# Retuned schedule: kept gate/up weight sums, late gate/up buffer sets, and the seven-product units and tail of the second down projection

A Trainium2 kernel in raw Bass, reviewed for correctness before it was run.

## The reference

~~~python
import math
import jax, jax.numpy as jnp
from jax import lax
import numpy as np
D_MODEL = 2048
BATCH = 1
SEQ = 256
DEPTH = 2
CHUNK = 64
N_MIXERS = 4
HEAD_DIM = 128
MIX_HEADS = D_MODEL // HEAD_DIM
DIFF_QK_DIM = HEAD_DIM // 2
Q_BLOCK = 128
N_BUCKETS = 32
BUCKET_MAX_DIST = 128
GMLP_WIDTH = D_MODEL
GMLP_BLOCK = 128
GMLP_GROUPS = MIX_HEADS
SWA_WINDOW = 128
SWA_WINDOW_CHUNKS = SWA_WINDOW // CHUNK
SWA_KV_HEADS = MIX_HEADS // 4
SSM_WIDTH = D_MODEL // 2
SSM_GROUP = 16
SSM_GROUPS = SSM_WIDTH // SSM_GROUP
SSM_STATE = 64
MEM_LEN = 256
MEM_HEADS = 4
MEM_WIDTH = MEM_HEADS * HEAD_DIM
FFN_HIDDEN = ((8 * D_MODEL // 3 + 255) // 256) * 256
A_PROJ = 2 * MIX_HEADS * 2 * DIFF_QK_DIM + MIX_HEADS * HEAD_DIM
A_OUT = MIX_HEADS * HEAD_DIM
B_PROJ = 2 * GMLP_WIDTH
B_OUT = GMLP_WIDTH
C_PROJ = (MIX_HEADS + 2 * SWA_KV_HEADS) * HEAD_DIM
C_OUT = MIX_HEADS * HEAD_DIM
D_PROJ = SSM_WIDTH
D_OUT = SSM_WIDTH
EPS = 1e-6
kernel_name = 'hybrid_chunk_causal_trunk'
def rms_norm(x, g):
    xf = x.astype(jnp.float32)
    y = xf * lax.rsqrt(jnp.mean(xf * xf, axis=-1, keepdims=True) + EPS)
    return (y * g.astype(jnp.float32)).astype(x.dtype)
def t5_bucket(rel):
    half = N_BUCKETS // 2
    max_exact = half // 2
    n = jnp.abs(rel)
    large = max_exact + (jnp.log(jnp.maximum(n, 1).astype(jnp.float32) / max_exact)
                         / math.log(BUCKET_MAX_DIST / max_exact) * (half - max_exact)).astype(jnp.int32)
    large = jnp.minimum(large, half - 1)
    return jnp.where(rel > 0, half, 0) + jnp.where(n < max_exact, n, large)
def diff_attention(p, rel_bias, q_g, k_g, lq1, lk1, lq2, lk2, subln_g, lambda_init):
    B_, S_, _ = p.shape
    H, dq, dv = MIX_HEADS, DIFF_QK_DIM, HEAD_DIM
    f32 = jnp.float32
    q, k, v = jnp.split(p, [H * 2 * dq, 2 * H * 2 * dq], axis=-1)
    q = rms_norm(q.reshape(B_, S_, H, 2, dq), q_g) * dq ** -0.5
    k = rms_norm(k.reshape(B_, S_, H, 2, dq), k_g)
    q = q.transpose(3, 0, 2, 1, 4)
    k = k.transpose(3, 0, 2, 1, 4)
    v = v.reshape(B_, S_, H, dv).transpose(0, 2, 1, 3).astype(f32)
    lam = (jnp.exp(jnp.sum(lq1.astype(f32) * lk1.astype(f32)))
           - jnp.exp(jnp.sum(lq2.astype(f32) * lk2.astype(f32))) + lambda_init)
    kpos = jnp.arange(S_)
    def block(start):
        qb = lax.dynamic_slice_in_dim(q, start, Q_BLOCK, axis=3)
        qpos = start + jnp.arange(Q_BLOCK)
        bias = rel_bias[t5_bucket(kpos[None, :] - qpos[:, None])]
        bias = bias.transpose(2, 0, 1).astype(f32)
        allowed = (kpos[None, :] // CHUNK) <= (qpos[:, None] // CHUNK)
        s = jnp.einsum('ibhqd,ibhkd->ibhqk', qb, k).astype(f32) + bias
        s = jnp.where(allowed, s, -jnp.inf)
        pr = jax.nn.softmax(s, axis=-1)
        attn = pr[0] - lam * pr[1]
        return jnp.einsum('bhqk,bhkd->bhqd', attn, v)
    o = lax.map(block, jnp.arange(0, S_, Q_BLOCK))
    o = o.transpose(1, 0, 3, 2, 4).reshape(B_, S_, H, dv)
    o = rms_norm(o, subln_g) * (1.0 - lambda_init)
    return o.reshape(B_, S_, H * dv).astype(p.dtype)
def spatial_gating_mlp(p, ln_g, ln_b, w_s, b_s):
    B_, S_, _ = p.shape
    f32 = jnp.float32
    z = jax.nn.gelu(p, approximate=False)
    u, v = jnp.split(z, 2, axis=-1)
    vf = v.astype(f32)
    mu = jnp.mean(vf, axis=-1, keepdims=True)
    var = jnp.mean(jnp.square(vf - mu), axis=-1, keepdims=True)
    vn = (vf - mu) * lax.rsqrt(var + EPS) * ln_g.astype(f32) + ln_b.astype(f32)
    cg = GMLP_WIDTH // GMLP_GROUPS
    vn = vn.reshape(B_, S_ // GMLP_BLOCK, GMLP_BLOCK, GMLP_GROUPS, cg)
    pos = jnp.arange(GMLP_BLOCK)
    mask = (pos[None, :] // CHUNK) <= (pos[:, None] // CHUNK)
    ws = jnp.where(mask, w_s, 0).astype(f32)
    mixed = jnp.einsum('gij,bnjgc->bnigc', ws, vn) + b_s.T.astype(f32)[:, :, None]
    return (u.astype(f32) * mixed.reshape(B_, S_, GMLP_WIDTH)).astype(p.dtype)
def _shift_chunks(t, s):
    if s == 0:
        return t
    return jnp.concatenate([jnp.zeros_like(t[:, :s]), t[:, :-s]], axis=1)
def sliding_window_attention(p, rel_bias, q_g, k_g, sinks):
    B_, S_, _ = p.shape
    H, KVH, D = MIX_HEADS, SWA_KV_HEADS, HEAD_DIM
    G = H // KVH
    NC = S_ // CHUNK
    W = SWA_WINDOW_CHUNKS
    f32 = jnp.float32
    q, k, v = jnp.split(p, [H * D, (H + KVH) * D], axis=-1)
    q = rms_norm(q.reshape(B_, NC, CHUNK, KVH, G, D), q_g) * D ** -0.5
    k = rms_norm(k.reshape(B_, NC, CHUNK, KVH, D), k_g)
    v = v.reshape(B_, NC, CHUNK, KVH, D)
    kw = jnp.concatenate([_shift_chunks(k, s) for s in range(W - 1, -1, -1)], axis=2)
    vw = jnp.concatenate([_shift_chunks(v, s) for s in range(W - 1, -1, -1)], axis=2).astype(f32)
    qi = jnp.arange(CHUNK)[:, None]
    kj = jnp.arange(W * CHUNK)[None, :]
    bias = rel_bias[t5_bucket(kj - (W - 1) * CHUNK - qi)]
    bias = bias.transpose(2, 0, 1).reshape(KVH, G, CHUNK, W * CHUNK).astype(f32)
    shift = (W - 1) - kj // CHUNK
    valid = (jnp.arange(NC)[:, None] >= shift)[None, :, None, None, None, :]
    s = jnp.einsum('bnqkgd,bnjkd->bnkgqj', q, kw).astype(f32) + bias
    s = jnp.where(valid, s, -jnp.inf)
    sink = sinks.astype(f32).reshape(KVH, G)[None, None, :, :, None, None]
    m = jnp.maximum(jnp.max(s, axis=-1, keepdims=True), sink)
    e = jnp.exp(s - m)
    pr = e / (jnp.sum(e, axis=-1, keepdims=True) + jnp.exp(sink - m))
    o = jnp.einsum('bnkgqj,bnjkd->bnqkgd', pr, vw)
    return o.reshape(B_, S_, H * D).astype(p.dtype)
def _complex_affine_combine(e1, e2):
    a1r, a1i, b1r, b1i = e1
    a2r, a2i, b2r, b2i = e2
    return (a1r * a2r - a1i * a2i,
            a1r * a2i + a1i * a2r,
            a2r * b1r - a2i * b1i + b2r,
            a2r * b1i + a2i * b1r + b2i)
def s5_ssm(u, lam_re, lam_im, log_dt, b_re, b_im, c_re, c_im, d_skip, glu_w, glu_b):
    B_, S_, _ = u.shape
    f32 = jnp.float32
    uf = u.astype(f32).reshape(B_, S_, SSM_GROUPS, SSM_GROUP)
    lr, li = lam_re.astype(f32), lam_im.astype(f32)
    dt = jnp.exp(log_dt.astype(f32))[:, None]
    mag = jnp.exp(lr * dt)
    a_re, a_im = mag * jnp.cos(li * dt), mag * jnp.sin(li * dt)
    den = lr * lr + li * li
    f_re = ((a_re - 1.0) * lr + a_im * li) / den
    f_im = (a_im * lr - (a_re - 1.0) * li) / den
    br, bi = b_re.astype(f32), b_im.astype(f32)
    bb_re = f_re[..., None] * br - f_im[..., None] * bi
    bb_im = f_re[..., None] * bi + f_im[..., None] * br
    bu_re = jnp.einsum('bsgc,gpc->bsgp', uf, bb_re)
    bu_im = jnp.einsum('bsgc,gpc->bsgp', uf, bb_im)
    elems = (jnp.broadcast_to(a_re, bu_re.shape), jnp.broadcast_to(a_im, bu_re.shape), bu_re, bu_im)
    _, _, h_re, h_im = lax.associative_scan(_complex_affine_combine, elems, axis=1)
    y = (jnp.einsum('bsgp,gcp->bsgc', h_re, c_re.astype(f32))
         - jnp.einsum('bsgp,gcp->bsgc', h_im, c_im.astype(f32))
         + d_skip.astype(f32) * uf)
    y = jax.nn.gelu(y.reshape(B_, S_, SSM_WIDTH), approximate=False)
    g = y @ glu_w.astype(f32) + glu_b.astype(f32)
    out = g[..., :SSM_WIDTH] * jax.nn.sigmoid(g[..., SSM_WIDTH:])
    return out.astype(u.dtype)
def memory_attention(xq, mem_n, w_kv, q_g, k_g):
    B_, S_, _ = xq.shape
    M = mem_n.shape[1]
    f32 = jnp.float32
    q = rms_norm(xq.reshape(B_, S_, MEM_HEADS, HEAD_DIM), q_g) * HEAD_DIM ** -0.5
    k, v = jnp.split(mem_n @ w_kv, 2, axis=-1)
    k = rms_norm(k.reshape(B_, M, MEM_HEADS, HEAD_DIM), k_g)
    v = v.reshape(B_, M, MEM_HEADS, HEAD_DIM).astype(f32)
    s = jnp.einsum('bshd,bmhd->bhsm', q, k).astype(f32)
    pr = jax.nn.softmax(s, axis=-1)
    o = jnp.einsum('bhsm,bmhd->bshd', pr, v)
    return o.reshape(B_, S_, MEM_WIDTH).astype(xq.dtype)
def swiglu(h, w_gate, w_up, w_down):
    return (jax.nn.silu(h @ w_gate) * (h @ w_up)) @ w_down
def setup_inputs(seed: int = 0) -> dict:
    key = jax.random.key(seed)
    ks = iter(jax.random.split(key, 64))
    f32 = jnp.float32
    def nrm(shape, scale):
        return jax.random.normal(next(ks), shape, f32) * scale
    def gain(shape):
        return 1.0 + nrm(shape, 0.02)
    nA, nB, nC, nD = (len(range(m, DEPTH, N_MIXERS)) for m in range(N_MIXERS))
    L = DEPTH
    d = D_MODEL
    inp = {}
    inp['x'] = nrm((BATCH, SEQ, d), 1.0)
    inp['mem'] = nrm((BATCH, MEM_LEN, d), 1.0)
    inp['rel_bias'] = nrm((N_BUCKETS, MIX_HEADS), 0.5)
    inp['norm_mix_g'] = gain((L, d))
    inp['norm_mem_g'] = gain((L, d))
    inp['norm_ffn_g'] = gain((L, d))
    inp['mem_w_kv'] = nrm((L, d, 2 * MEM_WIDTH), d ** -0.5)
    inp['mem_q_norm_g'] = gain((L, HEAD_DIM))
    inp['mem_k_norm_g'] = gain((L, HEAD_DIM))
    inp['ffn_w_gate'] = nrm((L, d, FFN_HIDDEN), d ** -0.5)
    inp['ffn_w_up'] = nrm((L, d, FFN_HIDDEN), d ** -0.5)
    inp['ffn_w_down'] = nrm((L, FFN_HIDDEN, d), FFN_HIDDEN ** -0.5)
    inp['a_w_in'] = nrm((nA, d, A_PROJ + MEM_WIDTH), d ** -0.5)
    inp['a_w_out'] = nrm((nA, A_OUT + MEM_WIDTH, d), (A_OUT + MEM_WIDTH) ** -0.5)
    inp['a_q_norm_g'] = gain((nA, DIFF_QK_DIM))
    inp['a_k_norm_g'] = gain((nA, DIFF_QK_DIM))
    inp['a_lambda_q1'] = nrm((nA, DIFF_QK_DIM), 0.1)
    inp['a_lambda_k1'] = nrm((nA, DIFF_QK_DIM), 0.1)
    inp['a_lambda_q2'] = nrm((nA, DIFF_QK_DIM), 0.1)
    inp['a_lambda_k2'] = nrm((nA, DIFF_QK_DIM), 0.1)
    inp['a_subln_g'] = gain((nA, HEAD_DIM))
    inp['b_w_in'] = nrm((nB, d, B_PROJ + MEM_WIDTH), d ** -0.5)
    inp['b_w_out'] = nrm((nB, B_OUT + MEM_WIDTH, d), (B_OUT + MEM_WIDTH) ** -0.5)
    inp['b_ln_g'] = gain((nB, GMLP_WIDTH))
    inp['b_ln_b'] = nrm((nB, GMLP_WIDTH), 0.02)
    inp['b_w_s'] = nrm((nB, GMLP_GROUPS, GMLP_BLOCK, GMLP_BLOCK), GMLP_BLOCK ** -0.5)
    inp['b_b_s'] = 1.0 + nrm((nB, GMLP_GROUPS, GMLP_BLOCK), 0.1)
    inp['c_w_in'] = nrm((nC, d, C_PROJ + MEM_WIDTH), d ** -0.5)
    inp['c_w_out'] = nrm((nC, C_OUT + MEM_WIDTH, d), (C_OUT + MEM_WIDTH) ** -0.5)
    inp['c_q_norm_g'] = gain((nC, HEAD_DIM))
    inp['c_k_norm_g'] = gain((nC, HEAD_DIM))
    inp['c_sinks'] = nrm((nC, MIX_HEADS), 0.5)
    inp['d_w_in'] = nrm((nD, d, D_PROJ + MEM_WIDTH), d ** -0.5)
    inp['d_w_out'] = nrm((nD, D_OUT + MEM_WIDTH, d), (D_OUT + MEM_WIDTH) ** -0.5)
    inp['d_lambda_re'] = -0.5 + nrm((nD, SSM_GROUPS, SSM_STATE), 0.01)
    inp['d_lambda_im'] = (math.pi * jnp.arange(SSM_STATE, dtype=f32))[None, None, :] + nrm((nD, SSM_GROUPS, SSM_STATE), 0.01)
    inp['d_log_dt'] = jax.random.uniform(next(ks), (nD, SSM_GROUPS), f32, math.log(1e-3), math.log(1e-1))
    inp['d_B_re'] = nrm((nD, SSM_GROUPS, SSM_STATE, SSM_GROUP), (2 * SSM_GROUP) ** -0.5)
    inp['d_B_im'] = nrm((nD, SSM_GROUPS, SSM_STATE, SSM_GROUP), (2 * SSM_GROUP) ** -0.5)
    inp['d_C_re'] = nrm((nD, SSM_GROUPS, SSM_GROUP, SSM_STATE), 0.5)
    inp['d_C_im'] = nrm((nD, SSM_GROUPS, SSM_GROUP, SSM_STATE), 0.5)
    inp['d_D'] = nrm((nD, SSM_GROUPS, SSM_GROUP), 1.0)
    inp['d_glu_w'] = nrm((nD, SSM_WIDTH, 2 * SSM_WIDTH), SSM_WIDTH ** -0.5)
    inp['d_glu_b'] = nrm((nD, 2 * SSM_WIDTH), 0.02)
    return inp
def reference(x, mem, rel_bias,
              norm_mix_g, norm_mem_g, norm_ffn_g, mem_w_kv, mem_q_norm_g, mem_k_norm_g,
              ffn_w_gate, ffn_w_up, ffn_w_down,
              a_w_in, a_w_out, a_q_norm_g, a_k_norm_g, a_lambda_q1, a_lambda_k1, a_lambda_q2, a_lambda_k2, a_subln_g,
              b_w_in, b_w_out, b_ln_g, b_ln_b, b_w_s, b_b_s,
              c_w_in, c_w_out, c_q_norm_g, c_k_norm_g, c_sinks,
              d_w_in, d_w_out, d_lambda_re, d_lambda_im, d_log_dt, d_B_re, d_B_im, d_C_re, d_C_im, d_D, d_glu_w, d_glu_b):
    for i in range(DEPTH):
        m, j = i % N_MIXERS, i // N_MIXERS
        h = rms_norm(x, norm_mix_g[i])
        mem_n = rms_norm(mem, norm_mem_g[i])
        if m == 0:
            p = h @ a_w_in[j]
            lambda_init = 0.8 - 0.6 * math.exp(-0.3 * i)
            tok = diff_attention(p[..., :A_PROJ], rel_bias, a_q_norm_g[j], a_k_norm_g[j],
                                 a_lambda_q1[j], a_lambda_k1[j], a_lambda_q2[j], a_lambda_k2[j],
                                 a_subln_g[j], lambda_init)
            xq, w_out = p[..., A_PROJ:], a_w_out[j]
        elif m == 1:
            p = h @ b_w_in[j]
            tok = spatial_gating_mlp(p[..., :B_PROJ], b_ln_g[j], b_ln_b[j], b_w_s[j], b_b_s[j])
            xq, w_out = p[..., B_PROJ:], b_w_out[j]
        elif m == 2:
            p = h @ c_w_in[j]
            tok = sliding_window_attention(p[..., :C_PROJ], rel_bias, c_q_norm_g[j], c_k_norm_g[j], c_sinks[j])
            xq, w_out = p[..., C_PROJ:], c_w_out[j]
        else:
            p = h @ d_w_in[j]
            tok = s5_ssm(p[..., :D_PROJ], d_lambda_re[j], d_lambda_im[j], d_log_dt[j], d_B_re[j], d_B_im[j],
                         d_C_re[j], d_C_im[j], d_D[j], d_glu_w[j], d_glu_b[j])
            xq, w_out = p[..., D_PROJ:], d_w_out[j]
        cross = memory_attention(xq, mem_n, mem_w_kv[i], mem_q_norm_g[i], mem_k_norm_g[i])
        x = x + jnp.concatenate([tok, cross], axis=-1) @ w_out
        x = x + swiglu(rms_norm(x, norm_ffn_g[i]), ffn_w_gate[i], ffn_w_up[i], ffn_w_down[i])
    return x
_drawn_inputs = setup_inputs
def setup_inputs(seed=0):
    import zlib
    import numpy as np
    out = dict(_drawn_inputs(seed))
    spreads = {}
    factors = {'norm_mem_g': 8.0,
     'norm_ffn_g': 3.141,
     'mem_q_norm_g': 8.0,
     'mem_k_norm_g': 8.0,
     'a_q_norm_g': 4.082,
     'a_k_norm_g': 4.202,
     'a_subln_g': 4.044,
     'b_ln_g': 8.0,
     'b_ln_b': 8.0}
    for name, (base, spread) in spreads.items():
        noise = np.random.default_rng([zlib.crc32(name.encode()), seed]).standard_normal(out[name].shape)
        drawn = base * np.exp(spread * noise) if base else spread * noise
        out[name] = __import__('jax').numpy.asarray(drawn.astype(out[name].dtype))
    for name, factor in factors.items():
        out[name] = (out[name] * factor).astype(out[name].dtype)
    return out
~~~

## The kernel before

This version passed the check below.

Parts that the change does not touch are left out, as marked.

~~~python
import collections
import math
from contextlib import ExitStack
import numpy as np
import concourse.bass as bass
from concourse import mybir
F32 = mybir.dt.float32
F32R = mybir.dt.float32r
ALU = mybir.AluOpType
ACT = mybir.ActivationFunctionType
AX = mybir.AxisListType
P = 128
D = 2048
SEQ = 256
TOK = SEQ // P
MEM = 256
BLOCK = 512
KT = D // P
HEADS = 16
HD = 128
QK = 64
MEM_HEADS = 4
FFN = 5632
FT = FFN // P
OT = (D + MEM_HEADS * HD) // P
CHUNK_KT = 2
RING = 4
QT = D // BLOCK
HPB = BLOCK // HD
CHUNK = 64
BUCKETS = 32
MAX_DIST = 128
EPS = 1e-6
LAMBDA_INIT = 0.8 - 0.6 * math.exp(-0.3 * 0)
MASKED = -1e38
REL = 3 * P
IN_CHUNKS = KT // CHUNK_KT
OUT_CHUNKS = OT // CHUNK_KT
DOWN_CHUNKS = FT // CHUNK_KT
PAIRS = FFN // BLOCK
A_XQ = 3 * QT
B_XQ = 2 * QT
ROW_MEM, ROW_MIX, ROW_FFN = 0, 2 * KT, 4 * KT
ROW_MEM_Q, ROW_MEM_K = 6 * KT, 6 * KT + 2
ROW_AQ, ROW_AK, ROW_SUBLN = 6 * KT + 4, 6 * KT + 5, 6 * KT + 6
ROW_BS = 6 * KT + 7
ROWS = ROW_BS + HEADS
N_MEM, N_MIX0, N_FFN0, N_MIX1, N_LN, N_FFN1 = range(6)
A_BLOCKS = [("cross", 0, A_XQ)]
for group in range(QT):
    A_BLOCKS += [("keys", group, QT + group), ("queries", group, group), ("values", group, 2 * QT + group)]
B_BLOCKS = ([("cross", 1, B_XQ)] + [("spatial", j, QT + j) for j in range(QT)]
            + [("gated", j, j) for j in range(QT)])
OUT_ORDER = (0, 1, 2, 3, 8, 9, 4, 5, 6, 7)
OUT_EARLY = 8
OUT_SPARE = 6
TAIL_CHUNKS = ([(b, c) for b in range(2) for c in range(OUT_SPARE)]
               + [(b, c) for b in range(2) for c in range(OUT_SPARE, OUT_EARLY)])
END_CHUNKS = ([(2, c) for c in range(OUT_SPARE)] + [(b, c) for b in range(2) for c in range(OUT_EARLY, len(OUT_ORDER))]
              + [(2, c) for c in range(OUT_SPARE, len(OUT_ORDER))])
END_NORM, END_APPLY, END_TRANSPOSE = 0, 1, 4
END_SUM = (END_CHUNKS.index((1, OUT_EARLY)), END_CHUNKS.index((2, OUT_SPARE)))
END_SUM_T = (END_SUM[1] + 1, END_SUM[1] + 3)
AHEAD = 3
HOOK = 4
KEYS_HOOK = 5
CROSS_HOOK = 7
class Plan:
    def __init__(self, units, sevens=(), tail=0, kept=None):
        self.units, self.sevens, self.kept = units, sevens, kept
        self.seq = [(u, g) for u in range(units - tail) for g in range(2)]
        self.seq += [(u, g) for g in range(2) for u in range(units - tail, units)]
        self.first = tuple(2 * u for u in sevens)
        self.second = tuple(2 * u + 1 for u in sevens)
        self.after = tuple(2 * u + 2 for u in sevens)
GATE_UP_FIRST, GATE_UP_LAST = Plan(IN_CHUNKS, (4, 6)), Plan(IN_CHUNKS, (2, 4, 6))
GATE_UP_EARLY, GATE_UP_LATE = Plan(IN_CHUNKS, (2, 3, 4, 6), kept=2), Plan(IN_CHUNKS, (2, 3, 4, 6), kept=3)
LATE = (FT - 4 * HPB) // HPB + 1
LATE_SETS = {PAIRS - 2: (0, 2, 0), PAIRS - 1: (2, 2, 2)}
SPILL, FETCH = (1, 3, 5, 7), (1, 3, 5, 7)
GATE_UP_PARTS = tuple(u // 2 for u in GATE_UP_LAST.sevens)
KEPT_PAIRS = [range(1, last + 1) for last in (9, 8)]
KEPT = [(layer, pair) for layer in range(2) for pair in KEPT_PAIRS[layer]]
KEPT_AT = ((-1, 12, 21, 30, 39, 49, 58, 67, 76, 85, 97), (18, 27, 37, 47, 57, 66))
assert len(KEPT) == sum(len(steps) for steps in KEPT_AT)
KEPT_SUM, KEPT_HIGH, KEPT_LOW = 0, 1, 2
KEPT_LOADS, KEPT_STORES_HIGH, KEPT_STORES_LOW = (2, 3), (8, 9), (10, 11)
KEPT_FETCHES = (-2, -1, 1, 2, 4, 5, 7, 8)
MIXER_LOADS = (12, 25, 33)
SPILL_AGAIN = (5, 6, 7, 8)
X_AGAIN = (KEPT_AT[0][-1] + 12 + 3, KEPT_AT[1][-1] + 12 + 3)
def plan_of(layer, pair):
    if pair == 0:
        return GATE_UP_FIRST
    if pair in KEPT_PAIRS[layer]:
        return GATE_UP_EARLY if pair < LATE else GATE_UP_LATE
    return GATE_UP_LAST
def kept_step(layer, at, after):
    if at - after not in KEPT_AT[layer]:
        return None
    return KEPT_AT[layer].index(at - after) + layer * len(KEPT_AT[0])
MIX_PLACE = {2: 2, 4: 0, 6: 1, 3: 3}
MIX_ORDER = ((2, 4, 3, 6), (2, 4, 6))
MIX_SPLIT = ((4, 3, 6, 2), (4, 6, 2))
OUT_EXTRA = (9, 10, 11)
MIX_EXTRA, MIX_AGAIN = 3, 1
GATE_HOOK = 3
PAIR_CHUNKS = 2 * IN_CHUNKS
TAIL_UNITS = 4
DOWN = (Plan(DOWN_CHUNKS, (4, 6, 8, 11, 13, 15, 18, 20)), Plan(DOWN_CHUNKS, (5, 7, 10, 12, 15, 17), TAIL_UNITS))
OUT = (Plan(OUT_CHUNKS, (5, 8)), Plan(OUT_CHUNKS, (5, 8)))
OUT_MADE = ((1, 1), (2, 2))
OUT_MAKE, OUT_HIGH, OUT_LOW = 4, 3, 2
OUT_HOOKS = (3, 5)
MIX_MAKE, MIX_HIGH, MIX_LOW = 6, 5, 4
GATE_UP_HIGH, GATE_UP_LOW = ((1, 3, 6, 8), (4, 7, 9)), ((2, 4, 7, 9), (5, 8, 10))
DOWN_NEXT = 7
DOWN_DONE = 2 * DOWN_CHUNKS - TAIL_UNITS
DOWN_DONE_T = DOWN_DONE + 2
APPLY = 2
PIECES = KT // CHUNK_KT
WARMING = (5, 5)
CATCH_UP = (6, 7)
CROSS_UNITS = [(2 * pair, t) for t in range(TOK) for pair in range(MEM_HEADS // 2)]
DIFF_PARTS = ((1, 0, 2 * P), (0, 2 * P, P))
DIFF_WIDTH = 3 * P
DIFF_TILES = ((1, 0), (1, 1), (0, 0))
GROUP_UNITS = HPB
FIRST_UNIT = {"cross 0": 0, "diff": len(CROSS_UNITS), "cross 1": len(CROSS_UNITS) + HEADS}
DIFF_HOOKS = (3, 6, 4)
def unit_steps(at, count, every, transpose_at, output_at):
    def unit(offset):
        n = (at - offset) // every
        return n if (at - offset) % every == 0 and 0 <= n < count else None
    return unit(0), unit(transpose_at), unit(output_at)
def diff_steps(at):
    return unit_steps(at, GROUP_UNITS, 6, 5, 6)
def tail_steps(at):
    return unit_steps(at, GROUP_UNITS, 4, 3, 4)
def cross_steps(at):
    return unit_steps(at, len(CROSS_UNITS), 4, 2, 3)
def t5_bucket(rel):
    half = BUCKETS // 2
    exact = half // 2
    n = np.abs(rel)
    x = np.log(np.maximum(n, 1).astype(np.float32) / np.float32(exact))
    large = exact + (x / np.float32(math.log(MAX_DIST / exact)) * np.float32(half - exact)).astype(np.int32)
    large = np.minimum(large, half - 1)
    return np.where(rel > 0, half, 0) + np.where(n < exact, n, large)
def bucket_runs():
    b = t5_bucket(np.arange(REL - 1) - (2 * P - 1))
    runs, start = [], 0
    for r in range(1, REL):
        if r == REL - 1 or b[r] != b[start]:
            runs.append((int(b[start]), start, r))
            start = r
    return runs
class Tally:
    def __init__(self):
        self.n = collections.Counter()
    def add(self, name, by=1):
        self.n[name] += by
    def at(self, name, more=0):
        return self.n[name] + more
def trunk(nc, x, mem, rel_bias, norm_mix_g, norm_mem_g, norm_ffn_g, mem_w_kv, mem_q_norm_g,
          mem_k_norm_g, ffn_w_gate, ffn_w_up, ffn_w_down, a_w_in, a_w_out, a_q_norm_g, a_k_norm_g,
          a_lambda_q1, a_lambda_k1, a_lambda_q2, a_lambda_k2, a_subln_g, b_w_in, b_w_out, b_ln_g,
          b_ln_b, b_w_s, b_b_s, out):
    ctx = ExitStack()
    with ctx:
        sem = lambda name: ctx.enter_context(nc.semaphore(name))
        sb = lambda name, shape, dt=F32: ctx.enter_context(nc.sbuf_tensor(name, shape, dt))
        guest = ExitStack()
        x_hi = guest.enter_context(nc.sbuf_tensor("x_hi", [P, 4, BLOCK], F32R))
        x_lo = guest.enter_context(nc.sbuf_tensor("x_lo", [P, 4, BLOCK], F32R))
        guest.close()
        guest.enter_context(nc.sbuf_tensor("kept_x", [P, 4, BLOCK], F32))
        x_raw = guest.enter_context(nc.sbuf_tensor("x_raw", [P, 4, BLOCK], F32))
        guest.close()
        kept_raw = guest.enter_context(nc.sbuf_tensor("kept_raw", [P, 4, BLOCK], F32))
        guest.close()
        x_res = sb("x_res", [P, TOK, D])
        raw = sb("raw", [P, RING, CHUNK_KT, BLOCK])
        w_hi = sb("w_hi", [P, RING, CHUNK_KT, BLOCK], F32R)
        w_lo = sb("w_lo", [P, RING, CHUNK_KT, BLOCK], F32R)
        partial = guest.enter_context(nc.sbuf_tensor("partial", [P, 2 * TOK, BLOCK], F32))
        mix_hi = guest.enter_context(nc.sbuf_tensor("mix_hi", [P, 2, 4, P], F32R))
        mix_lo = guest.enter_context(nc.sbuf_tensor("mix_lo", [P, 2, 4, P], F32R))
        guest.close()
        guest.enter_context(nc.sbuf_tensor("kept_d", [P, 2 * TOK * BLOCK + 2 * 4 * P], F32))
        mix_raw = guest.enter_context(nc.sbuf_tensor("mix_raw", [P, 2, 4, P], F32))
        guest.close()
        side = sb("side", [P, TOK, D])
        guest.enter_context(nc.sbuf_tensor("kept_k", [P, 4, P], F32))
        mix_raw2 = guest.enter_context(nc.sbuf_tensor("mix_raw2", [P, 4, P], F32))
        guest.close()
        mix_hi2 = guest.enter_context(nc.sbuf_tensor("mix_hi2", [P, 4, P], F32R))
        mix_lo2 = guest.enter_context(nc.sbuf_tensor("mix_lo2", [P, 4, P], F32R))
        guest.close()
        mem_kT = sb("mem_kT", [P, 2, MEM_HEADS, MEM])
        mix_hi3 = guest.enter_context(nc.sbuf_tensor("mix_hi3", [P, 4, P], F32R))
        mix_lo3 = guest.enter_context(nc.sbuf_tensor("mix_lo3", [P, 4, P], F32R))
        guest.close()
        guest.enter_context(nc.sbuf_tensor("kept_m", [P, 4, P], F32))
        mix_raw3 = guest.enter_context(nc.sbuf_tensor("mix_raw3", [P, 4, P], F32))
        guest.close()
        mem_v = sb("mem_v", [P, 2, TOK, BLOCK])
        y = sb("y", [P, TOK, BLOCK])
        ident = sb("ident", [P, P])
        cols = sb("cols", [P, ROWS])
        rstd = sb("rstd", [P, 6, TOK])
        ssq = sb("ssq", [P, TOK, QT])
        ss = sb("ss", [P, 16])
        r2 = sb("r2", [P, 16])
        halves = sb("halves", [P, 16])
        pow_in = sb("pow_in", [P, 2, 16])
        pow_out = sb("pow_out", [P, 2, 16])
        lam = sb("lam", [P, 8])
        stat = sb("stat", [P, 2, 16])
        cross_sum = sb("cross_sum", [P, TOK, MEM_HEADS])
        bn = sb("bn", [P, TOK, QT, 6])
        mv = sb("mv", [P, TOK, 2])
        guest.enter_context(nc.sbuf_tensor("kept_h", [P, KT, SEQ], F32))
        down_raw = [guest.enter_context(nc.sbuf_tensor(f"down_raw{i}", [P, 4, BLOCK], F32)) for i in range(2)]
        guest.close()
        mem_raw = guest.enter_context(nc.sbuf_tensor("mem_raw", [P, KT, SEQ], F32))
        guest.close()
        hT_hi = sb("hT_hi", [P, KT, SEQ], F32R)
        hT_lo = sb("hT_lo", [P, KT, SEQ], F32R)
        tenant = ExitStack()
        tsb = lambda name, shape: tenant.enter_context(nc.sbuf_tensor(name, shape, F32))
        between = 2 * (FT - OT) * SEQ
        tsb("kept_a", [P, OT, SEQ])
        kT = tsb("kT", [P, 2, HPB, SEQ])
        qT = tsb("qT", [P, 2, HPB, SEQ])
        e_buf = tsb("e_buf", [P, 2, 2, SEQ])
        at_T = tsb("at_T", [P, 2, HPB * P])
        v_a = tsb("v_a", [P, 2, TOK, BLOCK])
        xq_a = tsb("xq_a", [P, MEM_HEADS, SEQ])
        tenant.close()
        tsb("kept_b", [P, OT, SEQ])
        v_b = tsb("v_b", [P, TOK, D])
        tsb("attention_b", [P, 2 * HPB, SEQ])
        xq_b = tsb("xq_b", [P, MEM_HEADS, SEQ])
        ws_raw = tsb("ws_raw", [P, HEADS, P])
        ws_T = tsb("ws_T", [P, HEADS, P])
        u_b = tsb("u_b", [P, TOK, BLOCK])
        assert (TOK * D + 3 * HPB * SEQ + 2 * HEADS * P + TOK * BLOCK) <= between
        tenant.close()
        tsb("kept_c", [P, FT + KT, SEQ])
        table = tsb("table", [P, P])
        lam_in = tsb("lam_in", [P, 4, QK])
        biasT = tsb("biasT", [HEADS, BUCKETS])
        rel_row = tsb("rel_row", [HEADS, REL])
        tenant.close()
        used_raw = tsb("used_raw", [P, 4, BLOCK])
        tenant.close()
        tsb("kept_f", [P, OT, SEQ])
        out_hi, out_lo = [], []
        for i in (1, 0):
            out_hi.insert(0, tenant.enter_context(nc.sbuf_tensor(f"out_hi{i}", [P, 4, BLOCK], F32R)))
            out_lo.insert(0, tenant.enter_context(nc.sbuf_tensor(f"out_lo{i}", [P, 4, BLOCK], F32R)))
        tenant.close()
        tsb("kept_g", [P, OT, SEQ])
        out_raw = []
        for i in (1, 0):
            tsb(f"kept_o{i}", [P, 4, BLOCK])
            out_raw.insert(0, tsb(f"out_raw{i}", [P, 4, BLOCK]))
        tenant.close()
        tsb("kept_e", [P, FT - 4 * HPB, SEQ])
        sum_raw = [tsb(f"sum_raw{i}", [P, 4, BLOCK]) for i in (1, 0)][::-1]
        tenant.close()
        aT_lo = sb("aT_lo", [P, FT, SEQ], F32R)
        aT_hi = sb("aT_hi", [P, FT, SEQ], F32R)
        def four_tiles(tensor, k):
            return tensor[:, k:k + 2 * HPB, :].rearrange("p (s a) q -> p s (a q)", a=2)
        gate_up_sums = [(four_tiles(aT_hi, k), four_tiles(aT_lo, k), sum_raw[i])
                        for i, k in enumerate((FT - 2 * HPB, FT - 4 * HPB))]
        gate_up_sums.append((x_hi[:, :, :], x_lo[:, :, :], x_raw))
        mixes_at = [(mix_hi[:, i], mix_lo[:, i], mix_raw[:, i]) for i in range(2)]
        mixes_at.append((mix_hi2[:, :, :], mix_lo2[:, :, :], mix_raw2[:, :, :]))
        mixes_at.append((mix_hi3[:, :, :], mix_lo3[:, :, :], mix_raw3[:, :, :]))
        def buffers(layer, pair):
            if pair == 0:
                return [gate_up_sums[1], gate_up_sums[0]]
            plan = plan_of(layer, pair)
            if plan.kept is None:
                return [gate_up_sums[i] for i in LATE_SETS[pair]]
            made = iter([gate_up_sums[(pair + i) % 2 if pair < LATE else 0] for i in range(len(plan.sevens) - 1)])
            return [gate_up_sums[2] if u == plan.kept else next(made) for u in plan.sevens]
        def uses_since(weights, history):
            if weights[2] in history:
                return history[::-1].index(weights[2])
            return len(history)
        in_stream = [(four_tiles(hT_hi, k), four_tiles(hT_lo, k), down_raw[i]) for i, k in enumerate((0, KT // 2))]
        in_hidden = (four_tiles(aT_hi, 0), four_tiles(aT_lo, 0), used_raw)
        down_sums = [[(in_stream[1], other)[i % 2] for i in range(len(plan.sevens))]
                     for plan, other in zip(DOWN, (in_stream[0], in_hidden))]
        out_sums = [(out_hi[i][:, :, :], out_lo[i][:, :, :], out_raw[i]) for i in range(2)]
        out_sets = [[out_sums[i % 2] for i in range(len(plan.sevens))] for plan in OUT]
        raw_tiles = raw[:, :, :, :].rearrange("p r a n -> p (r a) n")
        oT_lo = aT_lo[:, 0:OT, :]
        oT_hi = aT_hi[:, FT - OT:FT, :]
        xqT = (xq_a, xq_b)
        e_diff = e_buf[:, :, :, :].rearrange("p u c k -> p (u c k)")[:, 0:2 * DIFF_WIDTH].rearrange("p (i k) -> p i k", i=2)
        mem_T = ((aT_hi[:, 0:KT, :], aT_lo[:, OT:OT + KT, :]),
                 (aT_hi[:, FT - OT:FT - OT + KT, :], aT_lo[:, 0:KT, :]))
        bias = side[:, :, :].rearrange("p t (h k) -> p (t h) k", k=SEQ)
        bank = [ctx.enter_context(nc.psum_tensor(f"bank{i}", [P, BLOCK], F32)) for i in range(8)]
        O_BANKS, T_BANKS, MIX_BANKS, S_BANK, AT_BANK = 4, 6, 6, 6, 7
        x_dram = nc.dram_tensor("x_dram", [P, TOK, D], F32, kind="Internal").ap()
        kept_dram = nc.dram_tensor("kept_dram", [len(KEPT), 2, P, 4, BLOCK], F32, kind="Internal").ap()
        rel_dram = nc.dram_tensor("rel_dram", [HEADS, REL], F32, kind="Internal").ap()
# ... lines 314 to 399 left out
        STREAM_GAIN = (ROW_FFN, ROW_MIX + KT, ROW_FFN + KT)
        ROOTS = [(TOK, N_MEM), (TOK * HPB, None), (TOK, N_MIX0), (TOK * HPB, None), (TOK * HPB, None)]
# ... lines 402 to 407 left out
        GIVEN = {norm: q + 1 for q, (_, norm) in enumerate(ROOTS) if norm is not None}
# ... lines 409 to 424 left out
        SPARE_BLOCK = ("stream", 2)
        DOWN_LAST = ("stream", 2 * QT - 1)
        kept_uses, uses = [], 0
        for layer in range(2):
            uses += sum(len(plan.sevens) for plan in OUT) * layer
            for pair in range(PAIRS):
                for u in plan_of(layer, pair).sevens:
                    uses += 1
                    if u == plan_of(layer, pair).kept:
                        kept_uses.append(uses)
            uses += sum(len(plan.sevens) for plan in DOWN)
        block = ctx.enter_context(nc.Block())
        @block.sync
        def _(sp):
# ... lines 439 to 454 left out
            def kept_transfers(layer, at):
                for i, (after, w) in enumerate(zip(KEPT_LOADS, (ffn_w_gate, ffn_w_up))):
                    n = kept_step(layer, at, after)
                    if n is not None:
                        if i == 0 and n == 0:
                            sp.wait_ge(pow_asked, GIVEN[N_MIX0])
                        elif i == 0 and n == len(KEPT_AT[0]):
                            sp.wait_ge(x_spilled, 16 * 2 * QT)
                        if n > 0:
# ... lines 464 to 467 left out
                        sp.dma_start(kept_raw[:, CHUNK_KT * i:CHUNK_KT * (i + 1), :], ktiles(w[at_layer])[:, part, columns(pair)]
                                     ).then_inc(kept_loaded, 16)
                for half, (places, ready, tile) in enumerate(((KEPT_STORES_HIGH, kept_high, x_hi), (KEPT_STORES_LOW, kept_low, x_lo))):
                    stored = (high_stored, low_stored)[half]
                    for i, after in enumerate(places):
# ... lines 473 to 477 left out
                if 0 <= at - X_AGAIN[layer] < QT:
                    j = at - X_AGAIN[layer]
                    for stored in (high_stored, low_stored):
                        sp.wait_ge(stored, 32 * sum(len(steps) for steps in KEPT_AT[:layer + 1]))
                    if layer == 0:
                        sp.dma_start(x_res[:, :, columns(j)], x_t[:, :, columns(j)]).then_inc(x_loaded[j], 16)
                    else:
                        sp.dma_start(x_res[:, :, columns(j)], x_dram[:, :, columns(j)]).then_inc(x_fetched, 16)
            def kept_fetch(layer, pair, at):
                if pair in KEPT_PAIRS[layer] and at in KEPT_FETCHES:
                    i = KEPT_FETCHES.index(at)
                    n = KEPT.index((layer, pair))
# ... lines 490 to 518 left out
            for layer, (w_in, w_out, blocks) in enumerate(((a_w_in, a_w_out, A_BLOCKS), (b_w_in, b_w_out, B_BLOCKS))):
# ... lines 520 to 526 left out
                else:
                    for half, plan in enumerate(OUT):
                        for n, (u, g) in enumerate(plan.seq):
                            load_block(w_out[0], 2 * half + g, [OUT_ORDER[u]])
                            if half == 0:
                                kept_transfers(1, len(blocks) * IN_CHUNKS + n)
                for pair in range(PAIRS):
                    for c in range(IN_CHUNKS):
                        for g, w in enumerate((ffn_w_gate, ffn_w_up)):
                            load(ktiles(w[layer]), c * CHUNK_KT, pair * BLOCK)
                            kept_fetch(layer, pair, 2 * c + g)
                            kept_fetch(layer, pair + 1, 2 * c + g - PAIR_CHUNKS)
                for half, plan in enumerate(DOWN):
                    for u, g in plan.seq:
                        load_block(ffn_w_down[layer], 2 * half + g, [u])
        @block.tensor
        def _(pe):
# ... lines 544 to 711 left out
            def run_pair(pair, plan, side_T, weights, banks, events, fresh=False, end=False, order=None, split=None, extra_mix=False):
# ... lines 713 to 717 left out
                for c, (u, g) in enumerate(plan.seq):
# ... lines 719 to 728 left out
                    elif c in plan.second:
                        i = plan.second.index(c)
                        seven_second(side_T, order[u], i % 2 if pair >= PAIRS else MIX_PLACE[u], weights[i], adds, sums, i == 0, i == len(plan.sevens) - 1,
                                     u == plan.kept)
                        if i == len(plan.sevens) - 1:
# ... lines 734 to 879 left out
            for layer, blocks in enumerate((A_BLOCKS, B_BLOCKS)):
# ... lines 881 to 909 left out
                else:
                    banks = (2 * parity[0], 2 * (parity[0] ^ 1))
                    run_pair(PAIRS + 1, OUT[0], mixer_T, out_sets[0], banks, {HOOK: [("mix", QT - 1)], HOOK + 2: [("gated", QT - 1)]},
                             fresh=True, order=OUT_ORDER)
                    run_pair(PAIRS, OUT[1], mixer_T, out_sets[1], banks, {OUT_HOOKS[0]: [("stream", 0)], OUT_HOOKS[1]: [("stream", 1)]},
                             fresh=True, order=OUT_ORDER, extra_mix=True)
                    events = {OUT_HOOKS[0]: [("stream", 2)], OUT_HOOKS[1]: [("stream", 3)]}
                run_pair(0, plan_of(layer, 0), stream_T, buffers(layer, 0), banks, events, split=MIX_SPLIT[layer])
                hidden = {GATE_HOOK: [("hidden", 0)]}
                for pair in range(1, PAIRS):
                    run_pair(pair, plan_of(layer, pair), stream_T, buffers(layer, pair), banks, hidden)
                run_pair(PAIRS, DOWN[0], hidden_T, down_sums[0], banks, hidden, fresh=True)
                if layer == 0:
                    events = {HOOK: [("stream", 0)], DOWN_NEXT: [("stream", 1)],
                              DOWN_DONE_T: [("collected", 0), ("stream", 2)]}
                else:
                    events = {DOWN_NEXT: [("final", 1)]}
                run_pair(PAIRS + 1, DOWN[1], hidden_T, down_sums[1], banks, events, fresh=True, end=(layer == 1))
                parity[0] ^= 1
                previous = [("stream", QT - 1)]
        @block.scalar
        def _(act):
# ... lines 932 to 994 left out
            NORM_OF = {"keys": N_MIX0, "queries": N_MIX0, "values": N_MIX0, "mem_keys": N_MEM, "mem_values": N_MEM}
# ... lines 996 to 1051 left out
            def high_kept(layer, at):
# ... lines 1053 to 1057 left out
                if layer == 1 and at in SPILL_AGAIN:
                    spill(SPILL_AGAIN.index(at))
                n = kept_step(layer, at, KEPT_HIGH)
                if n is not None:
                    act.wait_ge(kept_summed, n + 1)
# ... lines 1063 to 1084 left out
            def run_pair(pair, plan, weights, banks, events, mixes=None, end=False, early=(), made=None, layer=None):
# ... lines 1086 to 1088 left out
                for c in range(len(plan.seq)):
# ... lines 1090 to 1104 left out
                    if mixes is not None and c in mixes:
                        i = mixes.index(c)
                        if pair < PAIRS:
                            high_mix(MIX_PLACE[split[i]], MIX_ORDER[layer].index(split[i]) + 1 - i)
                        else:
# ... lines 1110 to 1243 left out
            for layer, blocks in enumerate((A_BLOCKS, B_BLOCKS)):
# ... lines 1245 to 1261 left out
                else:
                    banks = (2 * (parity[0] ^ 1), 2 * parity[0])
                    mixes = [tuple(c - OUT_HIGH for c in plan.first) for plan in OUT]
                    events = {0: [lambda: stage1("gated", QT - 1)], HOOK + 2: [lambda: stage2("gated", QT - 1)]}
                    run_pair(PAIRS + 1, OUT[0], out_sets[0], banks, events, mixes[0], made=OUT_MADE[0])
                    first = 2 * QT
                    events = {1: [lambda: stage1("stream", first)], 2: [lambda: stage1("stream", first + 1, untransposed=1)],
                              OUT_HOOKS[0]: [lambda: stage2("stream", first)], OUT_HOOKS[1]: [lambda: stage2("stream", first + 1)]}
                    events[OUT_EXTRA[1]] = [lambda: high_mix(MIX_PLACE[MIX_EXTRA], 2)]
                    run_pair(PAIRS, OUT[1], out_sets[1], banks, events, mixes[1], made=OUT_MADE[1])
                    events = {1: [lambda: stage1("stream", first + 2)], 2: [lambda: stage1("stream", first + 3, untransposed=1)],
                              OUT_HOOKS[0]: [lambda: stage2("stream", first + 2)], OUT_HOOKS[1]: [lambda: stage2("stream", first + 3)]}
# ... lines 1274 to 1281 left out
                def hidden_events(hidden):
                    return {0: [lambda: take_pair(layer)],
                            GATE_HOOK: [lambda: stage2("hidden", layer, hidden)]}
                for pair in range(1, PAIRS):
                    run_pair(pair, plan_of(layer, pair), buffers(layer, pair), banks, hidden_events(aT_hi[:, (pair - 1) * HPB:pair * HPB, :]),
                             early=(GATE_HOOK,))
                mixes = [tuple(c - MIX_HIGH for c in plan.first) for plan in DOWN]
                events = hidden_events(aT_hi[:, FT - HPB:FT, :])
                for j, c in enumerate(FETCH):
                    events.setdefault(c, []).append(lambda j=j: fetch(j))
                run_pair(PAIRS, DOWN[0], down_sums[0], banks, events, mixes[0])
                if layer == 0:
                    events = {0: [lambda: stage1("stream", QT)], 1: [lambda: stage1("stream", QT + 1, untransposed=1)],
                              HOOK: [lambda: stage2("stream", QT)], DOWN_NEXT: [lambda: stage2("stream", QT + 1)],
                              DOWN_DONE: [lambda: stage1("stream", QT + 2)], DOWN_DONE_T: [lambda: stage2("stream", QT + 2)]}
                else:
                    events = {2: [lambda: store(0), lambda: store(1)], DOWN_DONE_T: [lambda: store(2)]}
                run_pair(PAIRS + 1, DOWN[1], down_sums[1], banks, events, mixes[1], end=(layer == 1))
                parity[0] ^= 1
                previous = [DOWN_LAST]
# ... lines 1302 to 1306 left out
        def _(dve):
# ... lines 1308 to 1337 left out
            def sum_kept(layer, at):
                n = kept_step(layer, at, KEPT_SUM)
                if n is not None:
                    dve.wait_ge(kept_loaded, 32 * (n + 1))
                    wait(dve, low_stored, 32 * n)
                    link(first_sums_of(x_raw, kept_raw, 0))
                    last_sums_of(x_raw, kept_raw, 0).then_inc(kept_summed, 1)
                n = kept_step(layer, at, KEPT_LOW)
                if n is not None:
                    dve.wait_ge(kept_high, n + 1)
# ... lines 1348 to 1452 left out
            GROUPS = {"keys": BLOCK // QK, "queries": BLOCK // QK, "mem_keys": HPB, "cross": HPB, "outputs": HPB}
            NORM_OF = {"keys": N_MIX0, "queries": N_MIX0, "mem_keys": N_MEM, "outputs": None}
# ... lines 1455 to 1586 left out
            def run_pair(pair, plan, weights, banks, events, mixes=None, half=None, end=False, early=(), make=MIX_MAKE,
# ... lines 1588 to 1593 left out
                for c in range(len(plan.seq)):
# ... lines 1595 to 1624 left out
                    if mixes is not None and c in mixes:
                        i = mixes.index(c)
                        low_mix(i % 2 if pair >= PAIRS else MIX_PLACE[split[i]])
                    if plan.sevens and c == plan.after[-1]:
                        collect(sums, half)
# ... lines 1630 to 1765 left out
            for layer, blocks in enumerate((A_BLOCKS, B_BLOCKS)):
# ... lines 1767 to 1789 left out
                else:
# ... lines 1791 to 1795 left out
                    fetches[0] += 1
                    run_pair(PAIRS + 1, OUT[0], out_sets[0], banks, events, mixes[0], half=0, **mixer)
                    def take_out(half):
                        dve.wait_ge(chunk_used, tally.at("chunk", -AHEAD - 1))
                        adds = pair_banks(PAIRS + 1 - half, *banks)[0]
                        for g in range(2):
                            last = add_stream(2 * half + g, adds[g::2])
# ... lines 1803 to 1807 left out
                    events[OUT_EXTRA[2]] = [lambda: low_mix(MIX_PLACE[MIX_EXTRA])]
                    run_pair(PAIRS, OUT[1], out_sets[1], banks, events, mixes[1], half=1, **mixer)
                    events = {0: [lambda: take_out(1)], OUT_HOOKS[0]: [lambda: stage2("stream", first + 2)],
                              OUT_HOOKS[1]: [lambda: stage2("stream", first + 3)]}
                run_pair(0, plan_of(layer, 0), buffers(layer, 0), banks, events, GATE_UP_LOW[layer], layer=layer)
                def hidden_events(pair, part):
                    hidden = (aT_lo[:, part, :], aT_hi[:, part, :])
                    return {0: [lambda: take_pair(pair_banks(pair - 1, *banks)[0], layer, pair == PAIRS)],
                            GATE_HOOK: [lambda: stage2("hidden", layer, hidden)]}
                for pair in range(1, PAIRS):
                    run_pair(pair, plan_of(layer, pair), buffers(layer, pair), banks, hidden_events(pair, slice((pair - 1) * HPB, pair * HPB)),
                             early=(GATE_HOOK,))
                mixes = [tuple(c - MIX_LOW for c in plan.first) for plan in DOWN]
                events = hidden_events(PAIRS, slice(FT - HPB, FT))
                fetches[0] += 1
                run_pair(PAIRS, DOWN[0], down_sums[0], banks, events, mixes[0], half=0)
                first_adds = pair_banks(PAIRS, *banks)[0]
                down_adds[0] = pair_banks(PAIRS + 1, *banks)[0]
                ready = y_ready if layer == 0 else x_final
                def take_first():
# ... lines 1828 to 1835 left out
                if layer == 0:
                    events.update({HOOK: [lambda: stage2("stream", QT)], DOWN_NEXT: [lambda: stage2("stream", QT + 1)],
                                   DOWN_DONE_T: [lambda: stage2("stream", QT + 2)]})
                run_pair(PAIRS + 1, DOWN[1], down_sums[1], banks, events, mixes[1], half=1, end=(layer == 1))
                parity[0] ^= 1
                previous = [DOWN_LAST]
# ... lines 1842 to 1864 left out
_INS = ["x", "mem", "rel_bias", "norm_mix_g", "norm_mem_g", "norm_ffn_g", "mem_w_kv", "mem_q_norm_g",
# ... lines 1866 to 1868 left out
def kernel(**inputs):
# ... lines 1870 to 1875 left out
    for name in _INS:
        a = _np.ascontiguousarray(inputs[name])
        arrays[f"in_{name}_dram"] = a
        args.append(nc.dram_tensor(f"in_{name}_dram", a.shape, _mybir.dt.from_np(a.dtype), kind="ExternalInput").ap())
    args.append(nc.dram_tensor("out_0_dram", (1, SEQ, D), _mybir.dt.float32, kind="ExternalOutput").ap())
# ... lines 1881 to 1884 left out
~~~

## The change

The change cuts the pre-built ("kept") gate/up weight sums to seven pairs per layer. Their load, sum, round and store steps are spread further apart, so that no engine waits on a transfer just issued. Pair 8 now runs the ordinary three-unit plan and builds its sums in the `x_hi`/`x_lo` set and the last `aT` set. The second down-projection half gains a seventh seven-product unit, and its one-column-block tail shrinks from four units to three to make room.

~~~diff
--- before.py
+++ after.py
@@ -75,17 +75,17 @@
         self.after = tuple(2 * u + 2 for u in sevens)
 GATE_UP_FIRST, GATE_UP_LAST = Plan(IN_CHUNKS, (4, 6)), Plan(IN_CHUNKS, (2, 4, 6))
 GATE_UP_EARLY, GATE_UP_LATE = Plan(IN_CHUNKS, (2, 3, 4, 6), kept=2), Plan(IN_CHUNKS, (2, 3, 4, 6), kept=3)
 LATE = (FT - 4 * HPB) // HPB + 1
-LATE_SETS = {PAIRS - 2: (0, 2, 0), PAIRS - 1: (2, 2, 2)}
+LATE_SETS = {PAIRS - 3: (2, 0, 2), PAIRS - 2: (0, 2, 0), PAIRS - 1: (2, 2, 2)}
 SPILL, FETCH = (1, 3, 5, 7), (1, 3, 5, 7)
 GATE_UP_PARTS = tuple(u // 2 for u in GATE_UP_LAST.sevens)
-KEPT_PAIRS = [range(1, last + 1) for last in (9, 8)]
+KEPT_PAIRS = [range(1, last + 1) for last in (7, 7)]
 KEPT = [(layer, pair) for layer in range(2) for pair in KEPT_PAIRS[layer]]
-KEPT_AT = ((-1, 12, 21, 30, 39, 49, 58, 67, 76, 85, 97), (18, 27, 37, 47, 57, 66))
+KEPT_AT = ((-1, 12, 23, 35, 47, 59, 71, 83, 95), (21, 33, 45, 57, 68))
 assert len(KEPT) == sum(len(steps) for steps in KEPT_AT)
-KEPT_SUM, KEPT_HIGH, KEPT_LOW = 0, 1, 2
-KEPT_LOADS, KEPT_STORES_HIGH, KEPT_STORES_LOW = (2, 3), (8, 9), (10, 11)
+KEPT_SUM, KEPT_HIGH, KEPT_LOW = 0, 2, 3
+KEPT_LOADS, KEPT_STORES_HIGH, KEPT_STORES_LOW = (1, 2), (10, 11), (12, 13)
 KEPT_FETCHES = (-2, -1, 1, 2, 4, 5, 7, 8)
 MIXER_LOADS = (12, 25, 33)
 SPILL_AGAIN = (5, 6, 7, 8)
 X_AGAIN = (KEPT_AT[0][-1] + 12 + 3, KEPT_AT[1][-1] + 12 + 3)
@@ -105,10 +105,10 @@
 OUT_EXTRA = (9, 10, 11)
 MIX_EXTRA, MIX_AGAIN = 3, 1
 GATE_HOOK = 3
 PAIR_CHUNKS = 2 * IN_CHUNKS
-TAIL_UNITS = 4
-DOWN = (Plan(DOWN_CHUNKS, (4, 6, 8, 11, 13, 15, 18, 20)), Plan(DOWN_CHUNKS, (5, 7, 10, 12, 15, 17), TAIL_UNITS))
+TAIL_UNITS = 3
+DOWN = (Plan(DOWN_CHUNKS, (4, 6, 8, 11, 13, 15, 18, 20)), Plan(DOWN_CHUNKS, (5, 7, 9, 12, 14, 16, 18), TAIL_UNITS))
 OUT = (Plan(OUT_CHUNKS, (5, 8)), Plan(OUT_CHUNKS, (5, 8)))
 OUT_MADE = ((1, 1), (2, 2))
 OUT_MAKE, OUT_HIGH, OUT_LOW = 4, 3, 2
 OUT_HOOKS = (3, 5)
~~~

## The check

The check is the build for the chip, then a run in the instruction-level simulator with its race detector on. The run must end, and the outputs must be finite and agree with the reference within bounds. The ways it can end:

A. it passes
B. a data race: two accesses to the same memory (SBUF, PSUM or DRAM) that nothing orders, a PSUM bank conflict among them
C. a semaphore race: a wait that different increments can meet, or an increment or clear that is not ordered with a wait and can change what the wait sees
D. deadlock or hang: instructions wait on each other for ever, whether the build finds the cycle, the simulator stops, or the run times out
E. NaN or inf turns up in an output or on the way
F. wrong values: finite, but they differ from the reference by more than the check allows
G. a read of memory that was never written or still holds another tile's data, or an access out of bounds
H. the build refuses the kernel: no space, an operand or instruction that the hardware rules do not allow, or a check of the builder such as low-precision accumulation
I. the chip stops the program with an error

## The review, before the run

**Kept steps, counts.** `KEPT` has 7 + 7 = 14 entries and `KEPT_AT` has 9 + 5 = 14, so the assert holds. The last layer-1 step is 68, so its low pass runs at 68 + 3 = 71, the last index of the 72 B-block chunks. The layer-0 stores end at 95 + 13 = 108, where they ended before. Layer-1 stores end at 81 and `X_AGAIN` covers 83–86, inside the 72–91 range that SP visits. Safe.

**Kept steps, order.**
- The smallest gap is 11 (12→23, 57→68). The next load falls at +12, after the high stores at +10 and +11, and it overwrites only `kept_raw` (= `x_hi`).
- The last low store falls at +13, which is two past the next step. The old gap of 9 with a store at +11 gave the same distance.
- DVE protects `x_raw` itself with `wait(dve, low_stored, 32 * n)`. Loads now end at +2 instead of +3, so `kept_loaded` comes earlier.
- High to low is still one step, and sum to high is looser. No cycle appears.

**First kept load.** SP now waits for `pow_asked` at chunk 0 instead of chunk 1. This is safe if the MIX0 root is asked before DVE needs chunk 1. `ROOTS` puts it between two head-group roots that look like those of the two memory-key blocks, so it should be early. A small hang risk remains.

**Late sets.** Pair 8 writes hidden tiles 28–31, inside set 1 (28–35). `LATE_SETS[8] = (2, 0, 2)` avoids set 1. Set 0 (36–43) is last used in pair 9, and tiles 36–39 are written in pair 10. Set 2 was last read by pair 7's kept unit at chunks 4 and 5. `uses_since` derives the distances 3, 2, 1. Safe.

**Down sevens.**
- Firsts are 10, 14, 18, 24, 28, 32, 36.
- A mix place is remade at 12, 18, 22, 26, 30, after seconds 11, 15, 19, 25, 29. Safe.
- Unit 18 is below 22 − 3 = 19, so its two columns stay adjacent at 36 and 37, and `collect` runs at 38.
- `in_stream[1]` is now last read at 37. Stream 2 overwrites part of that set only at 43, after a PE transpose. Safe.

**Tail.** This place deserves the least trust. `DOWN_DONE` moves from 40 to 41, and column 0's last matmuls are in chunk 40. The block must therefore not be read before `chunk_used` reaches 41 (relative to this run).

The visible waits on finished banks use `dve.wait_ge(chunk_used, tally.at("chunk", -AHEAD - 1))`. That works because DVE at step c has already split chunk c + 3.
- In layer 0 at step 41, the next layer's chunk 44 has been split. The tally is 45 and the wait is for 41, which is correct.
- In layer 1 the run has `end=(layer == 1)`, so no chunk 44 should exist. The tally would stop at 44 after step 40, and the same expression waits only for 40.
- The old tail of 4 equals `AHEAD + 1`. At step 40 the tally was 44 and the wait was exactly 40, so the old kernel was right at the limit.

With a tail of 3, DVE could add column block 2 from PSUM while PE still accumulates chunk 40 into those banks. No later split in the final run supplies another wait. The PSUM page of the Trainium skill says a reader needs a semaphore tied to the producing matmul, by bank and quadrant, and that an overlap is a collision.

The body that takes this block is left out. A wait computed from `DOWN_DONE`, or a separate signal from PE, would close the suspicion. No visible line does, and no assert ties `TAIL_UNITS` to `AHEAD`.

**Numerics and space.** One more seven-product unit changes rounding only slightly, and no SBUF or PSUM tensor changes size.

Chances: A 0.38, B 0.45, C 0.02, D 0.07, E 0.01, F 0.03, G 0.02, H 0.01, I 0.01.

Forecast: B

## The result

The version failed with a data race.

~~~text
PsumBankConflict: PSUM bank conflict (core 0): DVE READ(bank0) and the earlier PE WRITE(bank0) both use PSUM bank 0, partitions 0-31, and nothing orders them: the earlier instruction is PE instruction #10241 and engine DVE is only synchronized with PE instructions through #10232. Two engines may not access one 2048-byte PSUM bank within the same 32-partition quadrant at the same time, reads included and whether or not their bytes overlap (here partitions 0-127 on PE and 0-127 on DVE): the bank is one single-ported RAM per partition and the hardware does not arbitrate. On trn2 the NEFF runs to completion and NRT reports TRAINIUM_NC_ERROR_TYPE_PSUM_COLLISION (NRT_EXEC_COMPLETED_WITH_ERR, code 1004), a colliding read can return corrupted data and a colliding Activation or DVE write is mostly dropped; measured for every pairing of a PE write, an Activation read or write and a DVE read or write in one block, clean across quadrants and across banks. Order the two with a semaphore wait, or put them on different banks. (neuron-cc's scheduler fences such pairs, in a pass concourse does not run; Tile serializes the accesses to each PSUM bank.)
Prior Instruction I-13935 :  PE Matmult out=[dt.float32@bank0_set:[[512, 128], [1, 512]]] in=[dt.float32r@w_hi_set+512:[[4096, 128], [1, 512]], dt.float32r@aT_lo_set+11008:[[11264, 128], [1, 128]]] start_tensor_calc=False stop_tensor_calc=True tile_size=(128, 128) tile_position=(0, 0) 
Current Instruction I-22931 : DVE TensorTensor wait:S[chunk_used]>=812 out=[dt.float32@x_res_set+1024:[[4096, 128], [1, 512]]] in=[dt.float32@bank0_set:[[512, 128], [1, 512]], dt.float32@x_res_set+1024:[[4096, 128], [1, 512]]] op=AluOpType.add 
~~~

## The repair

A later version passed the same check. Against the failing version:

~~~diff
--- before.py
+++ after.py
@@ -100,20 +100,20 @@
         return None
     return KEPT_AT[layer].index(at - after) + layer * len(KEPT_AT[0])
 MIX_PLACE = {2: 2, 4: 0, 6: 1, 3: 3}
 MIX_ORDER = ((2, 4, 3, 6), (2, 4, 6))
 MIX_SPLIT = ((4, 3, 6, 2), (4, 6, 2))
 OUT_EXTRA = (9, 10, 11)
 MIX_EXTRA, MIX_AGAIN = 3, 1
 GATE_HOOK = 3
 PAIR_CHUNKS = 2 * IN_CHUNKS
-TAIL_UNITS = 3
-DOWN = (Plan(DOWN_CHUNKS, (4, 6, 8, 11, 13, 15, 18, 20)), Plan(DOWN_CHUNKS, (5, 7, 9, 12, 14, 16, 18), TAIL_UNITS))
+TAIL_UNITS = 4
+DOWN = (Plan(DOWN_CHUNKS, (4, 6, 8, 11, 13, 15, 18, 20)), Plan(DOWN_CHUNKS, (5, 7, 9, 11, 13, 15, 17), TAIL_UNITS))
 OUT = (Plan(OUT_CHUNKS, (5, 8)), Plan(OUT_CHUNKS, (5, 8)))
 OUT_MADE = ((1, 1), (2, 2))
 OUT_MAKE, OUT_HIGH, OUT_LOW = 4, 3, 2
 OUT_HOOKS = (3, 5)
 MIX_MAKE, MIX_HIGH, MIX_LOW = 6, 5, 4
 GATE_UP_HIGH, GATE_UP_LOW = ((1, 3, 6, 8), (4, 7, 9)), ((2, 4, 7, 9), (5, 8, 10))
 DOWN_NEXT = 7
 DOWN_DONE = 2 * DOWN_CHUNKS - TAIL_UNITS
 DOWN_DONE_T = DOWN_DONE + 2
~~~

## Why

The cause is `TAIL_UNITS = 3`. A wait on the second down half was correct only for a tail of at least `AHEAD + 1 = 4`, and nothing in the printed code tied the two together.

**Which data collided.**
- The DVE instruction adds `bank0` into `x_res_set+1024`. A row of `x_res` is 4096 elements, so offset 1024 is token tile 0, column 1024. That is column block 2, the `g = 0` half of `DOWN[1]`.
- The PE instruction reads `aT_lo_set+11008`, and 11008 / 256 = 43, so it is hidden tile 43. That tile is the second half of unit 21, the last unit.
- Its `stop_tensor_calc=True` agrees: it is a closing matmul for block 2, token tile 0.

**Where that matmul sits.** `Plan` interleaves units 0 to 18 in chunks 0 to 37 when the tail is 3. It then puts units 19, 20, 21 of `g = 0` at chunks 38, 39, 40, and those of `g = 1` at 41, 42, 43. Block 2 therefore ends in chunk 40 of the run. With a tail of 4 it ends in chunk 39.

**What the wait covers.** Count each weight chunk once:
- A blocks, 13 × 8 = 104
- B blocks, 9 × 8 = 72
- memory keys and values, 4 × 8 = 32
- output projections, 2 × 40 = 80
- gate and up, 2 × 176 = 352
- down, 2 × 88 = 176

The total is 816. The last run holds 44 chunks and starts after 772. The DVE wait `S[chunk_used]>=812` therefore covers 40 of its chunks, 0 to 39, while block 2 needs chunk 40, which is a count of 813.

The number 812 is 816 - 4, which is what `tally.at("chunk", -AHEAD - 1)` gives once all chunks are tallied. It also places the fault in layer 1, because at least 376 chunks of layer 1 follow layer 0's last down run.

By that expression, and if the left-out add runs at step `DOWN_DONE`, a tail of 4 gives a wait for 812 at step 40, which is exactly enough. With the tail at 3 the step moves to 41. No chunk 44 exists to raise the tally, so the wait stays at 812.

PE numbers agree. If #10232 ends chunk 39, #10241 is nine instructions into chunk 40. Two hidden tiles × two token tiles × three products make twelve matmuls, and the ninth can be the last one for token tile 0. The left-out inner order would have to confirm this.

**The repair.**
- `TAIL_UNITS = 4` removes the fault. It moves block 2's last matmul back to chunk 39 and `DOWN_DONE` to 40, so a wait for 812 follows that matmul. This supplies the missing order and does not merely quiet the checker.
- The new list `(5, 7, 9, 11, 13, 15, 17)` goes with it. With a tail of 4, unit 18 lies in the tail. Chunks 36 and 37 would be `(18, 0)` and `(19, 0)`, so the `first`/`second` numbering for a unit 18 in the list would be wrong. The list alone would not cure the race.
- The seventh unit, the kept schedule and `LATE_SETS[PAIRS - 3]` remain in the passing version, so none of them is the cause.

The wait still rests on an unwritten bound. `assert TAIL_UNITS >= AHEAD + 1`, or a wait computed from `DOWN_DONE`, would make it explicit (not run).

**Not settled.** The lines that issue the failing add are left out. The value 812 fits the printed expression, but the exact text there is not shown. The checker stopped at this conflict, so later conflicts of the failing version are unknown.

## On a chip

Yes, it could do harm whenever the DVE read overlaps PE's chunk-40 matmuls. The Trainium skill's PSUM page says a PE write and a VectorE read of one bank and quadrant at once raise `PSUM_COLLISION` (status 1004) and give wrong data, and without an overlap an early read would still take a sum that lacks the last products. No chip run is shown, so how often the two would meet in time is open.

## The review in hindsight

The review was right in letter, place and mechanism. The deciding step was to count the tally at the end of the last run: "The tally would stop at 44 after step 40, and the same expression waits only for 40." Set against a last matmul in chunk 40, that leaves the wait one short, and the tool's 812 is this same 40 counted over the whole kernel (772 + 40).

Comparing the two layers also mattered. The review showed why layer 0 gets one more chunk in its tally and why `end=(layer == 1)` does not. It noted that the old tail of 4 was "right at the limit".

It kept 0.38 for a pass because the block's own wait is among the left-out lines, which is a fair reserve. Its small hang risk on the first kept load is closed by the repaired version, which keeps that schedule and passes.

## What to carry to other kernels

When a wait is written as "all issued so far minus a lookahead", check it in the last run, where nothing more is issued and the count stops growing. Any constant that moves the consumer's step or the producer's last chunk (here the tail length) must be compared with that lookahead, by counting the producer's chunk and the wait's value side by side. A read of a finished sum in PSUM needs its wait to cover the final matmul into that bank; a wait one chunk short leaves the read unordered with that matmul, and the checker reports it as a bank conflict.
